# A change to a kernel

A Trainium2 kernel in raw Bass. Each change is traced through the code before it is run; then its result is given, and at the end why.

## The inputs

From the reference program:

~~~python
D_MODEL = 1024
BATCH = 1
SEQ = 256
DEPTH = 2
RET_HEADS = 4
RET_QK_DIM = 128
RET_V_DIM = 256
MLSTM_HEADS = 4
MLSTM_QK_DIM = 128
MLSTM_V_DIM = 256
CONV_WIDTH = 4
CHUNK = 128
D_FF = -(-8 * D_MODEL // (3 * 256)) * 256
ROPE_BASE = 10000.0
NORM_EPS = 1e-5
DEEPNORM_ALPHA = (2 * DEPTH) ** 0.25
DEEPNORM_BETA = (8 * DEPTH) ** -0.25
RET_QK = RET_HEADS * RET_QK_DIM
RET_V = RET_HEADS * RET_V_DIM
ML_QK = MLSTM_HEADS * MLSTM_QK_DIM
ML_V = MLSTM_HEADS * MLSTM_V_DIM
IN_SIZES = (RET_QK, RET_QK, RET_V, RET_V, 2 * ML_QK, ML_V, ML_V, MLSTM_HEADS, MLSTM_HEADS, D_MODEL, D_MODEL)
IN_BETA = (1.0, 1.0, DEEPNORM_BETA, 1.0, 1.0, DEEPNORM_BETA, 1.0, 1.0, 1.0, 1.0, 1.0)
IN_OFFSETS = tuple(int(o) for o in np.cumsum(IN_SIZES)[:-1])
D_IN = int(sum(IN_SIZES))
HEAD_DIM = 64
D_MIX = D_MODEL
N_HEADS_TOTAL = D_MIX // HEAD_DIM
N_HEADS_DIL = N_HEADS_TOTAL // 2
N_LRU_BLOCKS = N_HEADS_TOTAL // 4
N_HEADS_SB = N_HEADS_TOTAL // 4
W_DIL = N_HEADS_DIL * HEAD_DIM
def setup_inputs(seed=0):
    out = dict(first_inputs(seed))
    for name, value in second_inputs(seed + 1).items():
        if name != "x":
            out[name + "_2"] = value
    return out
def setup_inputs(seed=0):
    import zlib
    import numpy as np
    out = dict(_drawn_inputs(seed))
    spreads = {}
    factors = {'b_merge': 8.0,
     'conv_b': 8.0,
     'ret_norm_g': 8.0,
     'mlstm_norm_g': 8.0,
     'norm_gain_2': 4.582,
     'conv_b_2': 3.469,
     'gate_a_b_2': 33.561,
     'gate_x_b_2': 22.343}
    for name, (base, spread) in spreads.items():
        noise = np.random.default_rng([zlib.crc32(name.encode()), seed]).standard_normal(out[name].shape)
        drawn = base * np.exp(spread * noise) if base else spread * noise
        out[name] = __import__('jax').numpy.asarray(drawn.astype(out[name].dtype))
    for name, factor in factors.items():
        out[name] = (out[name] * factor).astype(out[name].dtype)
    return out
~~~

## The kernel

This version passes the check below. Parts that the changes do not touch are left out, as marked.

~~~python
from contextlib import ExitStack
import numpy as np
import concourse.bass as bass
from concourse import mybir
F32 = mybir.dt.float32
F32R = mybir.dt.float32r
ALU = mybir.AluOpType
ACT = mybir.ActivationFunctionType
AX = mybir.AxisListType
P = 128
S = 256
D = 1024
DEPTH = 2
H = 4
DV = 256
# ... lines 16 to 23 left out
LINE = 64
# ... lines 25 to 41 left out
def constants():
# ... lines 43 to 51 left out
    dec = np.where(rel[None] >= 0, np.exp(lg[:, None, None] * np.maximum(rel, 0)[None]), 0.0) * 128.0 ** -0.5
# ... lines 53 to 77 left out
def units_of(A):
    out = []
    def cols(w, c0, n, skew=0):
# ... lines 81 to 153 left out
def tables(units):
    at, end, half, n, h, u = {}, {}, {}, 0, 0, 0
    for l in range(DEPTH):
        for name in B1:
            at[name, l], n = n, n + 1
            u += 1 if name == "gate" else 5 if (name, l) == ("mv0", 0) else 6 if name in ("dn0", "dn1") else 2
            end[name, l] = u
            if name in ("out1", "ff0", "ff1", "dn1") or (l == 1 and name in ("mv0", "mv1")):
# ... lines 162 to 185 left out
def program(nc, A, out):
# ... lines 187 to 193 left out
    top = ExitStack()
    with top:
        def sb(name, shape, dt=F32, ctx=top):
            return ctx.enter_context(nc.sbuf_tensor(name, shape, dt))
        def sem(name):
            return top.enter_context(nc.semaphore(name))
        cst = sb("cst", [P, NCST])
        par = sb("par", [P, DEPTH, NPAR])
        pick = sb("pick", [P, 8], F32R)
        sb("gap_par", [P, 40])
        raw = [sb(f"raw{i}", [P, KU * 512]) for i in range(RAW)]
        wh = [sb(f"wh{i}", [P, KU * 512 + LINE], F32R) for i in range(RING)]
        wl = [sb(f"wl{i}", [P, KU * 512 + LINE], F32R) for i in range(RING)]
        X = sb("X", [P, 2, D])
        xh = sb("xh", [P, 8, S], F32R)
        xl = sb("xl", [P, 8, S], F32R)
        rows2 = sb("rows2", [P, D])
        small = sb("small", [P, 256])
        hb = sb("hb", [P, DEPTH, 16])
        ls = sb("ls", [P, 8, 4])
        areas = ExitStack()
        with areas:
            a1 = lambda n, s, d=F32: sb(n, s, d, areas)
            mqk = a1("mqk", [P, 8, S])
            mv = a1("mv", [P, 2, H, 258])
            a1("gap", [P, LINE - 16])
            rqT = a1("rqT", [P, H, S])
            rkT = a1("rkT", [P, H, S])
            rv = a1("rv", [P, 2, D])
            hml = a1("hml", [P, 2, D])
            hret = a1("hret", [P, 2, D])
            ga = a1("ga", [P, 8, S])
# ... lines 226 to 231 stand in the diff
            orh, orl = a2("orh", [P, 8, S]), a2("orl", [P, 8, S])
            mxh, mxl = a2("mxh", [P, 8, S]), a2("mxl", [P, 8, S])
        with ExitStack() as areas:
            a3 = lambda n, s, d=F32R: sb(n, s, d, areas)
            hdh, hdl = a3("hdh", [P, 22, S]), a3("hdl", [P, 22, S])
        with ExitStack() as areas:
            sb("pad1", [P, 14400], F32, areas)
            rows = sb("rows", [P, 2, D], F32, areas)
        with ExitStack() as areas:
            sb("pad3", [P, 14400 + 2 * S], F32, areas)
            msplit = sb("msplit", [P, S], F32R, areas)
        with ExitStack() as areas:
            a4 = lambda n, s, d=F32: sb(n, s, d, areas)
# ... lines 245 to 253 left out
            zz = a4("zz", [P, H, 384])
            tp = [a4(f"tp{i}", [P, 384]) for i in range(5)]
        with ExitStack() as areas:
            sb("pad6", [P, 14848], F32, areas)
            gw = sb("gw", [P, 4, P], F32, areas)
        with ExitStack() as areas:
            sb("pad2", [P, 4096], F32, areas)
            ee = sb("ee", [P, H, 384], F32, areas)
        with ExitStack() as areas:
            sb("pad4", [P, 4096], F32, areas)
            eel = sb("eel", [P, H, 384], F32R, areas)
            below, ones = sb("below", [P, P], F32R, areas), sb("ones", [P, P], F32R, areas)
            sb("pad5", [P, 256], F32, areas)
            eeh = sb("eeh", [P, H, 384], F32R, areas)
        ps = [top.enter_context(nc.psum_tensor(f"ps{i}", [P, 512], F32)) for i in range(8)]
        s_raw = [sem(f"s_raw{i}") for i in range(RAW)]
        s_first = [sem(f"s_first{u}") for u in range(HEAD)]
        s_hi, s_lo, s_used, s_half = sem("s_hi"), sem("s_lo"), sem("s_used"), sem("s_half")
        s_free = [sem(f"s_free{i}") for i in range(4)]
        s_fill = [sem(f"s_fill{i}") for i in range(4)]
        s_drain = [sem(f"s_drain{i}") for i in range(4)]
        s_cst, s_par, s_x, s_warm, s_gw, s_row, s_row2, s_out, s_last = (
            sem(n) for n in ("s_cst", "s_par", "s_x", "s_warm", "s_gw", "s_row", "s_row2", "s_out", "s_last"))
        s_xT = [sem(f"s_xT{q}") for q in range(3)]
        s_xh, s_xl, s_xn, s_rm = sem("s_xh"), sem("s_xl"), sem("s_xn"), sem("s_rm")
# ... lines 279 to 286 stand in the diff
            sem("s_mixed"), sem("s_mixh"), sem("s_mix"), sem("s_gate"), sem("s_ffm"), sem("s_hidh"), sem("s_hid"), sem("s_hbias"))
        s_rope, s_den, s_prob, s_silu, s_yraw, s_yh, s_y = (
            sem("s_rope"), sem("s_den"), sem("s_prob"), sem("s_silu"), sem("s_yraw"), sem("s_yh"), sem("s_y"))
        s_ln, s_tail, s_stick, s_conv2, s_lra, s_lre, s_lrv, s_lrs = (
            sem("s_ln"), sem("s_tail"), sem("s_stick"), sem("s_conv2"), sem("s_lra"), sem("s_lre"), sem("s_lrv"), sem("s_lrs"))
        def C(name, a=0, b=None, rows_=P):
            o, n = CST[name]
            return cst[0:rows_, o + a:o + (n if b is None else b)]
# ... lines 295 to 297 left out
        ident = C("ident")
# ... lines 299 to 301 left out
        tok_half = lambda t: slice(P * t, P * t + P)
        col_half = lambda c: slice(512 * c, 512 * c + 512)
        def main(name, l):
            g = AT[name, l]
            return ps[2 * (g % 2)], ps[2 * (g % 2) + 1]
# ... lines 307 to 333 left out
        negM, tri = C("negm"), C("ptri")
        dall = hret[:, :, :].rearrange("p t c -> p (t c)")
        dd_of = lambda h: dall[:, 384 * h:384 * h + 384]
# ... lines 337 to 350 left out
        early = rv[:, :, :].rearrange("p t c -> p (t c)"), hret[:, :, :].rearrange("p t c -> p (t c)")
# ... lines 352 to 356 left out
        def sync(sp):
            for u in range(NU):
# ... lines 359 to 370 left out
                if u == 7:
                    sp.dma_start(cst[:, :], A["cst"]).then_inc(s_cst, 16)
                if u == 18:
                    sp.dma_start(X[:, :, :], A["x"].rearrange("(t p) c -> p t c", p=P)).then_inc(s_x, 16)
            for t in range(2):
                for c in range(2):
# ... lines 377 to 380 left out
                    sp.dma_start(out[P * t:P * t + P, col_half(c)], xn(t)[:, col_half(c)]).then_inc(s_out, 16)
            sp.wait_ge(s_out, 64)
        def gpsimd(pool):
            def power(o, in_, n, before, v, after):
                pool.wait_ge(before, v)
                pool.tensor_tensor(o, in_, C("mhalf", 0, n), ALU.pow).then_inc(after, 1)
# ... lines 387 to 390 left out
            pool.wait_ge(s_cst, 16)
# ... lines 392 to 417 left out
        def tensor(pe):
# ... lines 419 to 424 left out
            def mm(o, a, b, start):
                return pe.matmul(o, a, b, start=start, stop=False, skip_group_check=True)
# ... lines 427 to 525 left out
            def pair(a, b, l, ready, after, third, fifth):
                unit = [take() for _ in range(3)]
                for t in range(2):
                    bank = open_bank(a, l, t)
                    half_k(t, bank, xh, xl, ready, 0, unit[0], False)
                    half_k(t, bank, xh, xl, ready, KU, unit[1], True)
                    if t == 1:
                        third()
                    half_k(t, open_bank(b, l, t), xh, xl, ready, 0, unit[2], False, after if t == 0 else None)
                last = take()
                for t in range(2):
                    half_k(t, main(b, l)[t], xh, xl, ready, KU, last, True)
                    if t == 0:
                        fifth()
            def turn_x(l, tag, t, v, src, seen, q):
                bank, fill = open_aux(f"{tag}{t}{q}", l)
                pe.wait_ge(seen, v + 2 * t + q + 1)
                for g in range(4):
                    r = pe.transpose(bank[:, tok_half(g)], src[:, P * (4 * q + g):P * (4 * q + g) + P], ident)
                r.then_inc(fill, 1)
            def gate(l):
# ... lines 547 to 549 left out
                for k in range(nk):
                    both = wh[u % RING][:, P * k:P * k + P]
                    mm(bank[:, 0:S], both, xh[:, k, :], k == 0)
                    r = mm(bank[:, 0:S], both, xl[:, k, :], False)
                r.then_inc(s_used, 1)
            def gate_turn(l):
                bank, fill = open_aux("gt", l)
                if l == 0:
                    pe.wait_ge(s_cst, 16)
                main_done("gate", l, 0)
                for t in range(2):
                    r = mm(bank[:, 8 * t:8 * t + 8], g8[:, tok_half(t)], C("fold"), t == 0)
                r.then_inc(fill, 1)
            def gate_sums(l):
                bank, fill = open_aux("gm", l)
                pe.wait_ge(s_logf, l + 1)
                for t in range(2):
                    mm(bank[:, tok_half(t)], irep[:, tok_half(t)], ident, t == 0)
                mm(bank[:, 0:S], frep[:, 0:P], tri, False)
                mm(bank[:, P:S], frep[:, P:S], tri[:, 0:P], False).then_inc(fill, 1)
                bank, fill = open_aux("gb", l)
                mm(bank[:, 0:4], tri[:, 0:P], fcol[:, 0, :], True)
                mm(bank[:, 4:8], tri[:, P:S], fcol[:, 0, :], False)
                mm(bank[:, 4:8], tri[:, 0:P], fcol[:, 1, :], False).then_inc(fill, 1)
            def gate_floor(l):
                bank = aux("gb", l)[0]
                pe.wait_ge(s_gcol, l + 1)
                for t in range(2):
                    r = mm(bank[:, 4 * t:4 * t + 4], msplit[:, tok_half(t)], pick[:, 0:4], False)
# ... lines 579 to 582 left out
            def ml_scores(l, h):
                bank, fill = open_aux(f"s{h}", l)
                pe.wait_ge(s_mqk, l + 1)
                mm(bank[:, 0:S], mqk[:, 4 + h, 0:P], mqk[:, h, :], True)
                mm(bank[:, S:S + P], mqk[:, 4 + h, P:S], mqk[:, h, P:S], False).then_inc(fill, 1)
            def ml_values(l, h, t):
                bank, fill = open_aux(f"v{h}{t}", l)
                if t == 0:
                    aux_done(f"s{h}", l)
                if h == 0 and t == 0:
                    main_done("mv1", l, 0)
# ... lines 594 to 600 stand in the diff
                if h == 0:
                    pe.wait_ge(s_rot, 4 * l + 4)
                mm(bank[:, 0:S], rkT[:, h, 0:P], rqT[:, h, :], True)
                mm(bank[:, S:S + P], rkT[:, h, P:S], rqT[:, h, P:S], False).then_inc(fill, 1)
            def ret_values(l, h):
                bank, fill = open_aux(f"rp{h}", l)
# ... lines 607 to 616 stand in the diff
                if kp == 0:
                    pe.wait_ge(s_gated, seen)
                for k2 in range(2):
                    for t in range(2):
                        k = 2 * kp + k2
                        r = pe.transpose(bank[:, S * k2 + P * t:S * k2 + P * t + P], src[:, t, tok_half(k)], ident)
                r.then_inc(fill, 1)
# ... lines 624 to 641 left out
            def hidden_turn(l, j, t):
                bank, fill = open_aux(f"f{j}{t}", l)
                main_done(f"ff{j}", l, t)
                for k in range(2):
                    r = pe.transpose(bank[:, tok_half(k)], tmp[2 + t][:, tok_half(k)], ident)
# ... lines 647 to 654 left out
            nothing = lambda: None
            pe.wait_ge(s_warm, 1)
            for n in range(5):
                mm(ps[7][:, 0:S], gb[:, 0, 0:P], gb[:, 0, :], n == 0)
            for l in range(DEPTH):
                xw = x_whole(2 * l)
                one = lambda name, lh, ll, ready, mode, nu=2: group(SIDE1, steps, name, l, nu, lh, ll, ready, mode)
                if l == 0:
                    one("mv0", xh, xl, xw, "tok", 5)
                    one("mv1", xh, xl, xw, "tok")
                else:
                    pair("mv0", "mv1", l, x_part(2), lambda q: turn_x(0, "xb", 1, 4, X[:, 1, :], s_xn, q), nothing, nothing)
                gate(l)
                one("mqk0", xh, xl, xw, "col")
                one("mqk1", xh, xl, xw, "col")
                for name in ("rv0", "rv1"):
# ... lines 671 to 681 left out
                pair("ff0", "ff1", l, x_part(2 * l + 1), lambda q: turn_x(l, "xa", 1, 8 * l, X[:, 1, :], s_xn, q),
# ... lines 683 to 698 left out
            def dil_scores(l, pr):
# ... lines 700 to 702 left out
                for hh in range(2):
# ... lines 704 to 706 left out
                    mm(bank[:, P:P + S], q_[:, P:S], k_[:, :], False).then_inc(fill, 1)
# ... lines 708 to 725 left out
            def stick_scores(l, g):
                for h in (2 * g, 2 * g + 1):
# ... lines 728 to 734 left out
                    mm(bank[:, S:S + P], k_[:, P:S], q_[:, P:S], False).then_inc(fill, 1)
# ... lines 736 to 828 left out
            for l in range(DEPTH):
                tag, at = ("xb", 1) if l == 0 else ("2x", 0)
                one = lambda name, mode: group(SIDE2, steps2, name, l, 2, xh, xl, x_whole(4 + l), mode)
                pair("q", "k", l, x_part(4 + l), lambda q: turn_x(at, tag, 1, 4 * l, xn(1), s_rm, q), nothing, nothing)
# ... lines 833 to 837 left out
                project(l, nothing if l == DEPTH - 1 else lambda: [turn_x(0, "2x", 0, 4, xn(0), s_rm, q) for q in range(2)])
            assert use == NU
        def scalar(act):
# ... lines 841 to 846 left out
            def highs(upto):
                nonlocal high
                while high < min(upto, NU):
# ... lines 850 to 854 left out
                    if units[u][1] == 8:
                        hi, _, src = gate_columns_of(u)
                        act.activation(hi, src, ACT.Copy).then_inc(s_hi, 1)
                    else:
                        act.activation(stretch(wh, u, 0, m), source(u)[:, 0:m], ACT.Copy).then_inc(s_hi, 1)
# ... lines 860 to 863 left out
            def own(r):
                nonlocal count
                count += 1
                r.then_inc(s_act, 1)
                act.wait_ge(s_act, count)
            def main_full(name, l, t=1):
                act.wait_ge(*done(name, l, t))
            def freed_by(name, l, t):
                return freed(name, l, t)[0]
# ... lines 873 to 884 left out
            def split_x(tag, l, t, v):
                for q in range(2):
                    bank, fill, drained, n = aux(f"{tag}{t}{q}", l)
                    act.wait_ge(fill, n + 1)
                    act.activation(xh[:, 4 * q:4 * q + 4, tok_half(t)], bank[:, :].rearrange("p (k t) -> p k t", k=4), ACT.Copy).then_inc(s_xh, 1)
            def nle():
                act.preload_act_table_set("natural_log_exp_and_others")
            def exp_set():
# ... lines 893 to 900 stand in the diff
            def floor_of_max(l):
                act.wait_ge(s_gbias, l + 1)
                bank, _, drained, _ = aux("gb", l)
                act.activation(gcol[:, 1, :, :], bank[:, 0:8].rearrange("p (t h) -> p t h", t=2), ACT.Exp).then_inc(drained, 1)
            def decay(l, h):
                _, _, drained, n = aux(f"d{h}", l)
                act.wait_ge(drained, n + 1)
                act.activation(dd_of(h), dd_of(h), ACT.Exp).then_inc(s_dec, 1)
            def conv_bias(l, i, j):
                if j == 0:
                    name, o0 = f"mqk{i}", PAR["convw"][0] + 16 * i
                    main_full(name, l)
                    banks = main(name, l)
# ... lines 914 to 916 left out
                    r.then_inc(s_conv, 1)
            def silu_qk(l):
                act.preload_act_table_set("silu_and_others")
                free, v = freed("mqk1", l, 1)
                act.wait_ge(free, v + 1)
                act.activation(mqk[:, :, :], mqk[:, :, :], ACT.Silu).then_inc(s_mqk, 1)
            def ml_values(l, h, t):
                bank, _, drained, _ = aux(f"v{h}{t}", l)
                k = 2 * h + t
                act.wait_ge(s_vstat, 8 * l + k + 1)
                act.activation(small[:, 160 + k:161 + k], bank[:, 256:257], ACT.Abs)
                act.activation(hml[:, t, DV * h:DV * h + DV], bank[:, 0:256], ACT.Copy).then_inc(drained, 1)
# ... lines 929 to 935 stand in the diff
                    bank = main("r" + which, l)[b]
                    if which == "k":
                        act.wait_ge(s_rot, 4 * l + b + 1)
                    act.activation(tmp[3 + b][0:64, :], bank[64:P, :], ACT.Copy)
                    act.activation(tmp[3 + b][64:P, :], bank[0:64, :], ACT.Copy).then_inc(s_swap, 1)
            def ret_values(l, h):
                bank, _, drained, _ = aux(f"rp{h}", l)
                act.wait_ge(s_rstat, 4 * l + h + 1)
                act.activation(hret[:, :, DV * h:DV * h + DV], bank[:, :].rearrange("p (t d) -> p t d", t=2), ACT.Copy).then_inc(drained, 1)
            def merge_gate(l, dst, name, b0, o0):
                main_full(name, l)
                banks = main(name, l)
                if l == 0:
                    act.wait_ge(s_hbias, 1)
                for j in range(4):
                    r = act.activation(dst[:, b0 + j, :], banks[j // 2][:, S * (j % 2):S * (j % 2) + S], ACT.Tanh,
                                       bias=hb[:, l, o0 + b0 + j:o0 + b0 + j + 1], scale=0.5)
                    if j % 2 == 1:
                        r.then_inc(freed_by(name, l, j // 2), 1)
            def out_gate(l, i):
                name = ("rg0", "rg1", "mo0", "mo1")[i]
                main_full(name, l)
                for t in range(2):
                    if i:
                        act.wait_ge(s_gated, 8 * l + 2 * (i - 1) + t + 1)
                    bank, free = main(name, l)[t], freed_by(name, l, t)
                    if i < 2:
                        act.activation(tmp[t][:, :], bank[:, :], ACT.Silu).then_inc(free, 1)
                    else:
                        act.activation(tmp[t][:, :], bank[:, :], ACT.Tanh, scale=0.5).then_inc(free, 1)
            def spread(l, tag, kp, dst, gain):
                bank, fill, _, n = aux(f"{tag}{kp}", l)
                act.wait_ge(fill, n + 1)
                for k2 in range(2):
                    k = 2 * kp + k2
                    r = act.activation(dst[:, k, :], bank[:, S * k2:S * k2 + S], ACT.Copy, scale=R(gain, l, k, k + 1))
                r.then_inc(s_sph, 1)
            def mix_high(l, c):
                act.wait_ge(s_mixed, 2 * l + c + 1)
                act.activation(mxh[:, 4 * c:4 * c + 4, :], ga[:, 4 * c:4 * c + 4, :], ACT.Copy).then_inc(s_mixh, 1)
            def first_ff(l, j, t):
# ... lines 977 to 980 left out
                act.activation(tmp[t][:, 0:256], main(f"ff{j}", l)[t][:, 0:256], ACT.Silu).then_inc(s_gate, 1)
            def hidden_turn(l, j, t):
                bank, fill, drained, n = aux(f"f{j}{t}", l)
                act.wait_ge(fill, n + 1)
                act.activation(hdh[:, 2 * j:2 * j + 2, tok_half(t)], bank[:, 0:256].rearrange("p (k t) -> p k t", k=2), ACT.Copy).then_inc(s_hidh, 1)
            def hidden(l, j):
                name = f"ff{j}"
                main_full(name, l)
                a_, b_ = tmp[(2 * j) % 4], tmp[(2 * j + 1) % 4]
                if j >= 4:
                    act.wait_ge(s_hid, 9 * l + j - 3)
                act.activation(a_[:, :], main(name, l)[0][:, :], ACT.Silu).then_inc(freed_by(name, l, 0), 1)
                free, v = freed(name, l, 1)
                act.wait_ge(free, v + 1)
                act.activation(hdh[:, 2 * j:2 * j + 2, :].rearrange("p k t -> p (k t)"), b_[:, :], ACT.Copy).then_inc(s_hidh, 1)
            def squares(t, ready, value, rest):
                act.wait_ge(ready, value)
                act.activation(rest, X[:, t, 0:512], ACT.Square, scale=D ** -0.5, accum_out=st6[:, t, 0, 0:1]).then_inc(s_sq, 1)
# ... lines 999 to 1010 left out
            def pair(ev_a, ev_b, l, after, third, fifth):
                take(3)
                highs(use - 3 + RING)
                ev_a(0)
                after()
                ev_a(1)
                highs(use - 1 + RING)
                third()
                take()
                highs(use - 1 + RING)
                ev_b(0)
                fifth()
                ev_b(1)
            nle()
            for q, (k0, n) in enumerate(FIRST):
                act.wait_ge(s_xT[q], 16)
                act.activation(xh[:, k0:k0 + n, :], xT[:, k0:k0 + n, :], ACT.Copy).then_inc(s_xh, (1, 1, 2)[q])
# ... lines 1028 to 1034 left out
            nothing = lambda: None
# ... lines 1036 to 1074 left out
            def copy_q(l, t):
                main_full("q", l, t)
                act.activation(qk2[:, t, 0:8, :], main("q", l)[t][:, :].rearrange("p (h d) -> p h d", h=8), ACT.Copy,
                               scale=-0.125).then_inc(freed_by("q", l, t), 1)
            def copy_k(l, t):
                main_full("k", l, t)
                act.activation(qk2[:, t, 8:16, :], main("k", l)[t][:, :].rearrange("p (h d) -> p h d", h=8), ACT.Copy).then_inc(freed_by("k", l, t), 1)
            def rope_turn(l, c):
                for t in range(2):
                    bank, fill, drained, n = aux(f"2r{c}{t}", l)
                    act.wait_ge(fill, n + 1)
                    act.activation(qkT[:, 4 * c:4 * c + 4, tok_half(t)], bank[:, :].rearrange("p (g c) -> p g c", g=4), ACT.Copy).then_inc(drained, 1)
# ... lines 1087 to 1095 left out
            def dil_turn(l, pr):
                for hh in range(2):
                    bank, fill, drained, n = aux(f"2T{2 * pr + hh}", l)
                    act.wait_ge(fill, n + 1)
                    act.activation(probT[hh], bank[:, 0:384], ACT.Copy).then_inc(drained, 1)
            def y_high(k):
                act.activation(yh[:, k, :], sg2[:, k, :], ACT.Copy).then_inc(s_yh, 1)
# ... lines 1103 to 1106 left out
            def copy_av(l):
                main_full("av", l)
                for t in range(2):
                    act.activation(av[:, t, :], main("av", l)[t][:, :], ACT.Copy).then_inc(freed_by("av", l, t), 1)
# ... lines 1111 to 1116 left out
            def copy_cqk(l):
                main_full("cqk", l)
                for b in range(2):
                    act.activation(cqk[:, 2 * b:2 * b + 2, :].rearrange("p k t -> p (k t)"), main("cqk", l)[b][:, :], ACT.Copy).then_inc(
# ... lines 1121 to 1128 left out
            def stick_log(l):
                nle()
                for g in range(2):
                    act.activation(fe[g], fe[g], ACT.Ln, bias=C("ptri", 255, 256)).then_inc(s_ln, 1)
# ... lines 1133 to 1174 left out
            def stick_gate(l):
                main_full("cvg", l)
                bv, bg = main("cvg", l)
                act.activation(cv[:, :, :], bv[:, :].rearrange("p (t c) -> p t c", t=2), ACT.Copy).then_inc(freed_by("cvg", l, 0), 1)
# ... lines 1179 to 1182 left out
            for l in range(DEPTH):
# ... lines 1184 to 1203 left out
                for t in range(2):
# ... lines 1205 to 1210 left out
                    if end_of_all(l, t):
                        act.wait_ge(s_last, 1)
                        act.wait_ge(s_rms, 6)
                        act.activation(xn(t)[:, 0:512], xn(t)[:, 0:512], ACT.Copy, scale=rsd[:, t:t + 1]).then_inc(s_last, 1)
        def vector(dve):
# ... lines 1216 to 1222 left out
            def lows(upto):
                nonlocal low
                while low < min(upto, limit, NU):
# ... lines 1226 to 1229 left out
                    if n == 8:
                        hi, lo, src = gate_columns_of(u)
                        dve.tensor_tensor(lo, src, f32(hi), ALU.subtract).then_inc(s_lo, 2)
                    else:
                        dve.tensor_tensor(stretch(wl, u, a, nk * n), source(u)[:, a:nk * n], f32(stretch(wh, u, a, nk * n)),
                                          ALU.subtract).then_inc(s_lo, 1 if a else 2)
                    low += 1
            def first_half_low():
                nonlocal halved, limit
                u = low
                if u < high:
# ... lines 1241 to 1243 left out
                    dve.tensor_tensor(stretch(wl, u, 0, m), source(u)[:, 0:m], f32(stretch(wh, u, 0, m)), ALU.subtract).then_inc(s_lo, 1)
# ... lines 1245 to 1253 left out
            def own(r):
                nonlocal count
                count += 1
                r.then_inc(s_vec, 1)
                return count
            def after(n):
                dve.wait_ge(s_vec, n)
            def main_full(name, l, t=1):
                dve.wait_ge(*done(name, l, t))
            def freed_by(name, l, t):
                return freed(name, l, t)[0]
# ... lines 1265 to 1285 left out
            def log_series(f, e_, z, z2, s_, v, part):
                if part == 0:
                    dve.wait_ge(s_exp, v)
                    after(own(dve.tensor_scalar(z, e_, 2.0, None, ALU.add)))
# ... lines 1290 to 1292 left out
                    after(own(dve.tensor_scalar(s_, z2, 2.0 / 15, 2.0 / 13, ALU.mult, ALU.add)))
                for n in (11, 9) if part == 0 else (7, 5, 3):
                    after(own(dve.tensor_tensor(s_, s_, z2, ALU.mult)))
                    after(own(dve.tensor_scalar(s_, s_, 2.0 / n, None, ALU.add)))
                if part == 1:
                    after(own(dve.tensor_tensor(s_, s_, z2, ALU.mult)))
                    after(own(dve.tensor_scalar(s_, s_, 2.0, None, ALU.add)))
                    after(own(dve.tensor_tensor(s_, s_, z, ALU.mult)))
                    after(own(dve.scalar_tensor_tensor(out=f, in0=f, scalar=0.0, in1=s_, op0=ALU.min, op1=ALU.subtract)))
            def split_x(tag, l, t, v):
                for q in range(2):
                    bank, drained = aux_full(f"{tag}{t}{q}", l)
                    dve.wait_ge(s_xh, 4 * v + 2 * t + q + 1)
                    hi, lo = xh[:, 4 * q:4 * q + 4, tok_half(t)], xl[:, 4 * q:4 * q + 4, tok_half(t)]
                    dve.tensor_tensor(lo, bank[:, :].rearrange("p (k t) -> p k t", k=4), f32(hi), ALU.subtract).then_inc(drained, 1)
# ... lines 1308 to 1317 left out
            def running_max(l):
                bank, drained = aux_full("gm", l)
                after(own(dve.tensor_tensor_scan(mrow, bank[:, 0:S], C("negm"), 0.0, ALU.max, ALU.max)))
                after(own(dve.tensor_copy(msplit[:, :], mrow)))
                dve.tensor_tensor(msplit[64:P, :], mrow[64:P], f32(msplit[64:P, :]), ALU.subtract).then_inc(drained, 1)
                if l == 0:
                    own(dve.tensor_copy(pick[:, 0:4], C("pick")))
                bank, _ = aux_full("gb", l)
                dve.tensor_tensor(gcol[:, 0, :, :], icol, bank[:, 0:8].rearrange("p (t h) -> p t h", t=2), ALU.add).then_inc(s_gcol, 1)
            def decay(l, h):
                bank, drained = aux_full(f"d{h}", l)
                dve.wait_ge(s_gcol, l + 1)
                dd = dd_of(h)
                dve.scalar_tensor_tensor(out=dd[:, 0:S], in0=bank[:, 0:S], scalar=gcol[:, 0, 0, h:h + 1], in1=negM, op0=ALU.add, op1=ALU.min)
                dve.scalar_tensor_tensor(out=dd[:, S:S + P], in0=bank[:, P:S], scalar=gcol[:, 0, 1, h:h + 1], in1=negM[:, 0:P],
                                         op0=ALU.add, op1=ALU.min).then_inc(drained, 1)
            def conv_tap(l, i, j):
# ... lines 1335 to 1337 left out
                if j == 1:
                    dve.wait_ge(s_conv, 2 * l + i + 1)
                else:
                    after(count)
                for m in range(4):
                    o, x_ = mqk[:, 4 * i + m, s:S], main(name, l)[m // 2][:, S * (m % 2):S * (m % 2) + S - s]
                    r = dve.scalar_tensor_tensor(out=o, in0=x_, scalar=par[:, l, o0 + 4 * m + tap:o0 + 4 * m + tap + 1], in1=o,
                                                 op0=ALU.mult, op1=ALU.add)
                    if j == 3 and m % 2 == 1:
# ... lines 1347 to 1357 stand in the diff
                dve.bn_stats(small[:, 96 + 6 * k:102 + 6 * k], bank[:, 0:256]).then_inc(s_vstat, 1)
            def ml_variance(l):
                dve.wait_ge(s_vstat, 8 * l + 8)
                for k in range(8):
                    r = dve.bn_aggr(mva[:, k, :], small[:, 96 + 6 * k:102 + 6 * k])
                own(r)
                _, _, drained, n = aux("v31", l)
# ... lines 1365 to 1370 left out
                dve.tensor_scalar(mstd, mstd, LN_EPS, None, ALU.add).then_inc(s_mvar, 1)
            def ml_normal(l):
                dve.wait_ge(s_mstd, l + 1)
                after(own(dve.scalar_tensor_tensor(out=mstd, in0=mstd, scalar=0.5, in1=den8, op0=ALU.mult, op1=ALU.mult)))
                after(own(dve.scalar_tensor_tensor(out=mneg, in0=mva[:, :, 0], scalar=-1.0, in1=mstd, op0=ALU.mult, op1=ALU.mult)))
                for k in range(8):
                    o = hml[:, k % 2, DV * (k // 2):DV * (k // 2) + DV]
                    r = dve.tensor_scalar(o, o, mstd[:, k:k + 1], mneg[:, k:k + 1], ALU.mult, ALU.add)
                own(r)
            def rotate(l, which):
                name, dst = "r" + which, rqT if which == "q" else rkT
                cos, sin = (C(n).unsqueeze(1).broadcast_to([P, 2, S]) for n in ("cosr", "sinr"))
                for b in range(2):
                    o, other = dst[:, 2 * b:2 * b + 2, :], tmp[3 + b][:, :].rearrange("p (h t) -> p h t", h=2)
                    dve.wait_ge(s_swap, 4 * l + 2 * (which == "k") + b + 1)
                    dve.tensor_tensor(o, main(name, l)[b][:, :].rearrange("p (h t) -> p h t", h=2), cos, ALU.mult).then_inc(freed_by(name, l, b), 1)
                    after(own(dve.tensor_tensor(other, other, sin, ALU.mult)))
                    main_done(name, l, b)
# ... lines 1389 to 1397 stand in the diff
                    k = 2 * h + t
                    r = dve.bn_stats(small[:, 184 + 6 * k:190 + 6 * k], bank[:, DV * t:DV * t + DV])
                r.then_inc(s_rstat, 1)
            def ret_variance(l):
                dve.wait_ge(s_rstat, 4 * l + 4)
                for k in range(8):
                    r = dve.bn_aggr(rva[:, k, :], small[:, 184 + 6 * k:190 + 6 * k])
                after(own(r))
                dve.tensor_scalar(rstd8, rva[:, :, 1], LN_EPS, None, ALU.add).then_inc(s_rvar, 1)
            def ret_normal(l):
# ... lines 1408 to 1411 left out
                for k in range(8):
                    o = hret[:, k % 2, DV * (k // 2):DV * (k // 2) + DV]
                    r = dve.tensor_scalar(o, o, rstd8[:, k:k + 1], rneg[:, k:k + 1], ALU.mult, ALU.add)
                own(r)
            def out_gate(l, i):
                name = ("rg0", "rg1", "mo0", "mo1")[i]
                for t in range(2):
# ... lines 1419 to 1421 left out
                    o = (hret if i < 2 else hml)[:, t, col_half(i % 2)]
                    if i < 2:
                        dve.tensor_tensor(o, o, tmp[t][:, :], ALU.mult).then_inc(s_gated, 1)
                    else:
                        dve.scalar_tensor_tensor(out=o, in0=tmp[t][:, :], scalar=1.0, in1=o, op0=ALU.add, op1=ALU.mult).then_inc(s_gated, 1)
            def spread(l, tag, kp, hi, lo, gain, v):
                bank, drained = aux_full(f"{tag}{kp}", l)
                dve.wait_ge(s_sph, v)
                for k2 in range(2):
                    k = 2 * kp + k2
                    r = dve.scalar_tensor_tensor(out=lo[:, k, :], in0=bank[:, S * k2:S * k2 + S], scalar=R(gain, l, k, k + 1),
                                                 in1=f32(hi)[:, k, :], op0=ALU.mult, op1=ALU.subtract)
                r.then_inc(drained, 1)
            def merge(l, name, dst, c):
                main_full(name, l)
                for b in range(2):
                    o = dst[:, 4 * c + 2 * b:4 * c + 2 * b + 2, :].rearrange("p k t -> p (k t)")
                    dve.scalar_tensor_tensor(out=o, in0=o, scalar=1.0, in1=main(name, l)[b][:, :], op0=ALU.add,
                                             op1=ALU.mult).then_inc(freed_by(name, l, b), 1)
                if dst is gb:
# ... lines 1442 to 1444 left out
                    dve.tensor_tensor(o, o, o2, ALU.add).then_inc(s_mixed, 1)
                    dve.wait_ge(s_mixh, 2 * l + c + 1)
                    dve.tensor_tensor(mxl[:, 4 * c:4 * c + 4, :], o, f32(mxh[:, 4 * c:4 * c + 4, :]), ALU.subtract).then_inc(s_mix, 1)
            def residual(l, name, t, c, a):
                main_full(name, l, t)
                o = X[:, t, col_half(c)]
                dve.scalar_tensor_tensor(out=o, in0=o, scalar=a, in1=main(name, l)[t][:, :], op0=ALU.mult, op1=ALU.add).then_inc(
                    freed_by(name, l, t), 1)
# ... lines 1453 to 1462 left out
            def square_sum(x_, start_, sum_):
                return dve.tensor_tensor_reduce(x_[0], x_[1], x_[1], 1.0 / D, start_, ALU.mult, ALU.add, sum_)
            def mean_square(t, n, x_ready):
# ... lines 1466 to 1468 left out
                dve.tensor_tensor(rsd[:, t:t + 1], st6[:, t, 0, 0:1], rsd[:, t:t + 1], ALU.add).then_inc(s_ms, 1)
# ... lines 1470 to 1494 left out
            def normal(l, name, t, a, eps, n):
# ... lines 1496 to 1499 left out
                dve.tensor_scalar(rsd[:, t:t + 1], mv2[:, t, 1:2], eps, None, ALU.add).then_inc(s_var, 1)
# ... lines 1501 to 1505 left out
                for c in range(2):
                    after(count - 1 + c)
                    o = X[:, t, col_half(c)]
                    dve.scalar_tensor_tensor(out=o, in0=o, scalar=rsd[:, t:t + 1], in1=rows[:, 1, col_half(c)], op0=ALU.mult,
                                             op1=ALU.add).then_inc(s_xn, 1)
                if n == 4:
                    mean_square(t, t + 1, lambda: dve.wait_ge(s_xn, 12 + 2 * t + 2))
            def first_ff(l, j, t):
# ... lines 1514 to 1517 left out
                dve.tensor_tensor(tmp[2 + t][:, 0:256], tmp[t][:, 0:256], main(name, l)[t][:, 256:512], ALU.mult).then_inc(freed_by(name, l, t), 1)
            def hidden_turn(l, j, t):
                bank, drained = aux_full(f"f{j}{t}", l)
                dve.wait_ge(s_hidh, 13 * l + 2 * j + t + 1)
                hi, lo = hdh[:, 2 * j:2 * j + 2, tok_half(t)], hdl[:, 2 * j:2 * j + 2, tok_half(t)]
                dve.tensor_tensor(lo, bank[:, 0:256].rearrange("p (k t) -> p k t", k=2), f32(hi), ALU.subtract).then_inc(drained, 1)
            def hidden(l, j):
# ... lines 1525 to 1528 left out
                dve.tensor_tensor(b_[:, :], a_[:, :], main(name, l)[1][:, :], ALU.mult).then_inc(freed_by(name, l, 1), 1)
                dve.wait_ge(s_hidh, 13 * l + j + 3)
                flat2 = lambda a: a[:, 2 * j:2 * j + 2, :].rearrange("p k t -> p (k t)")
                dve.tensor_tensor(flat2(hdl), b_[:, :], f32(flat2(hdh)), ALU.subtract).then_inc(s_hid, 1)
# ... lines 1533 to 1558 left out
            def pair(ev_a, ev_b, l, turn, third, fifth):
                for i in range(3):
                    take()
                    lows(high)
                    highs(use - 1 - i + RING)
                ev_a(0)
                lows(high)
                turn()
                lift()
                lows(high)
                ev_a(1)
                lows(high)
                highs(use - 1 + RING)
                third()
                lows(high)
                take()
                lows(high)
                highs(use - 1 + RING)
                ev_b(0)
                fifth()
                lows(high)
                ev_b(1)
                lows(high)
# ... lines 1582 to 1593 left out
            for q, (k0, n) in enumerate(FIRST):
                dve.wait_ge(s_xh, (1, 2, 4)[q])
                dve.tensor_tensor(xl[:, k0:k0 + n, :], xT[:, k0:k0 + n, :], f32(xh[:, k0:k0 + n, :]), ALU.subtract).then_inc(s_xl, (1, 1, 2)[q])
                raise_high((2, 3, 4)[q])
                lows((2, 3, 4)[q])
            steps = {
                "gt": gate_columns, "lam": lambda_log, "ls1": lambda l: log_series(f8, *w8, l + 2, 0), "ls2": forget_log, "scan": running_max, "d": decay,
                "conv": conv_tap, "s": ml_scores, "v": ml_values, "hm1": ml_variance, "hm2": ml_normal,
                "rs": ret_scores, "rp": ret_values, "rn1": ret_variance, "rn2": ret_normal,
                "or": lambda l, kp: spread(l, "or", kp, orh, orl, "retg", 8 * l + kp + 1),
                "om": lambda l, kp: spread(l, "om", kp, omh, oml, "mlg", 8 * l + kp + 5), "f": hidden_turn,
            }
# ... lines 1606 to 1625 stand in the diff
                    one(name)
                for i, name in enumerate(("rg0", "rg1", "mo0", "mo1")):
                    one(name, lambda: out_gate(l, i))
                for c in range(2):
                    one(f"yr{c}", lambda: merge(l, f"yr{c}", ga, c))
                for c in range(2):
                    one(f"ym{c}", lambda: merge(l, f"ym{c}", gb, c))
                one("out0", lambda: first_columns(l, "out0", 2 * ALPHA))
                by_half("out1", l, 0, 2, lambda t: normal(l, "out1", t, 2 * ALPHA, 4 * LN_EPS, 2 * l + 1), lambda: split_x("xa", l, 0, 2 * l + 1))
                pair(lambda t: first_ff(l, 0, t), lambda t: first_ff(l, 1, t), l, lambda: split_x("xa", l, 1, 2 * l + 1),
# ... lines 1636 to 1639 left out
                by_half("dn1", l, 4 - l, 2 + l, lambda t: normal(l, "dn1", t, ALPHA, LN_EPS, 2 * l + 2), lambda: split_x("xb", l, 0, 2 * l + 2))
            def rope(l):
                main_done("k", l, 1)
                x1, x2 = qk2[:, :, :, 0:8], qk2[:, :, :, 8:16]
                c_ = C("c2").rearrange("p (t c) -> p t c", t=2).unsqueeze(2).broadcast_to([P, 2, 16, 8])
                s_ = C("s2").rearrange("p (t c) -> p t c", t=2).unsqueeze(2).broadcast_to([P, 2, 16, 8])
# ... lines 1646 to 1650 left out
                dve.tensor_tensor(x1, q4[0], q4[1], ALU.subtract)
                dve.tensor_tensor(x2, q4[2], q4[3], ALU.add).then_inc(s_rope, 1)
            def dil_scores(l, pr):
                for h in (2 * pr, 2 * pr + 1):
                    bank, drained = aux_full(f"2S{h}", l)
                    for t, (a, z) in enumerate(spans):
                        r = dve.tensor_tensor_reduce(tp[h % 4][:, a:z], bank[:, a:z], C("lnc", a, z), 1.0, 3.0e38, ALU.add, ALU.min,
# ... lines 1658 to 1666 left out
            def y_out(l, k, src, raised):
# ... lines 1668 to 1670 left out
                dve.tensor_tensor(yl[:, k, :], v, f32(yh[:, k, :]), ALU.subtract).then_inc(s_y, 1)
# ... lines 1672 to 1674 left out
            def silu_end(l, name, b, k, n):
                dve.wait_ge(s_silu, 4 * l + n)
                v = sg2[:, k:k + 2, :].rearrange("p k t -> p (k t)")
                dve.scalar_tensor_tensor(out=v, in0=v, scalar=1.0, in1=main(name, l)[b][:, :], op0=ALU.add, op1=ALU.mult).then_inc(
                    freed_by(name, l, b), 1)
# ... lines 1680 to 1683 left out
            def stick_scores(l, g):
                for h in (2 * g, 2 * g + 1):
                    bank, drained = aux_full(f"2c{h}", l)
                    dve.scalar_tensor_tensor(out=zz[:, h, :], in0=bank[:, 0:384], scalar=0.125, in1=C("negs"), op0=ALU.mult,
                                             op1=ALU.add).then_inc(drained, 1)
            def stick_tail(l, g):
                dve.wait_ge(s_ln, 2 * l + g + 1)
                hi, lo = ([a[:, 2 * g:2 * g + 2, :].rearrange("p h c -> p (h c)") for a in (eeh, eel)])
# ... lines 1692 to 1696 left out
                dve.tensor_tensor(lo, fe[g], f32(hi), ALU.subtract).then_inc(s_tail, 1)
            def stick_sums(l, g):
                for h in (2 * g, 2 * g + 1):
                    bank, drained = aux_full(f"2k{h}", l)
                    dve.tensor_tensor(zz[:, h, :], zz[:, h, :], bank[:, 0:384], ALU.subtract).then_inc(drained, 1)
# ... lines 1702 to 1704 left out
            def lru_in(l):
# ... lines 1706 to 1714 left out
                r.then_inc(freed_by("b", l, 0), 1)
# ... lines 1716 to 1830 left out
~~~

## The check

Each version is built for the chip and then run in the instruction-level simulator with its race detector on. The run must end, and the outputs must be finite and agree with the reference within bounds. A version can fail by a data race, a semaphore race, a deadlock, NaN or inf, wrong values, a read of memory that it has not written, or a refusal by the build. The simulator fills memory that was never written with NaN and refuses most reads of bytes that still belong to an earlier tile.

## Change 1, to the kernel above

~~~diff
--- before.py
+++ after.py
@@ -226,6 +226,20 @@
             gb = a1("gb", [P, 8, S])
             tmp = [a1(f"tmp{i}", [P, 512]) for i in range(5)]
         with ExitStack() as areas:
+            sb("pad7", [P, 2048], F32, areas)
+            mvh = sb("mvh", [P, 2, H, 258], F32R, areas)
+            sb("pad8", [P, LINE - 16], F32, areas)
+            ddh = sb("ddh", [P, H, 512], F32R, areas)
+            rvh = sb("rvh", [P, 2, D], F32R, areas)
+            sb("pad9", [P, 2048], F32, areas)
+            ddl = sb("ddl", [P, H, 384], F32R, areas)
+            sb("pad10", [P, 512], F32, areas)
+            mvl = sb("mvl", [P, 2, H, DV], F32R, areas)
+            rvl = sb("rvl", [P, 2, D], F32R, areas)
+            rdh = [sb(f"rdh{i}", [P, 512], F32R, areas) for i in range(2)]
+            sb("pad11", [P, 512], F32, areas)
+            rdl = [sb(f"rdl{i}", [P, 512], F32R, areas) for i in range(2)]
+        with ExitStack() as areas:
             a2 = lambda n, s, d=F32R: sb(n, s, d, areas)
             omh, oml = a2("omh", [P, 8, S]), a2("oml", [P, 8, S])
             a2("pad", [P, LINE])
@@ -279,8 +293,8 @@
         s_var, s_rstd, s_sq, s_ms, s_rms = sem("s_var"), sem("s_rstd"), sem("s_sq"), sem("s_ms"), sem("s_rms")
         s_vec, s_act = sem("s_vec"), sem("s_act")
         s_abs, s_exp, s_logf, s_gcol, s_gbias = sem("s_abs"), sem("s_exp"), sem("s_logf"), sem("s_gcol"), sem("s_gbias")
-        s_dec, s_conv, s_mqk, s_vstat, s_mvar, s_mstd = (
-            sem("s_dec"), sem("s_conv"), sem("s_mqk"), sem("s_vstat"), sem("s_mvar"), sem("s_mstd"))
+        s_mvh, s_rvh, s_dec, s_conv, s_mqk, s_vstat, s_mvar, s_mstd = (
+            sem("s_mvh"), sem("s_rvh"), sem("s_dec"), sem("s_conv"), sem("s_mqk"), sem("s_vstat"), sem("s_mvar"), sem("s_mstd"))
         s_swap, s_rot, s_rstat, s_rvar, s_rsd, s_gated, s_sph = (
             sem("s_swap"), sem("s_rot"), sem("s_rstat"), sem("s_rvar"), sem("s_rsd"), sem("s_gated"), sem("s_sph"))
         s_mixed, s_mixh, s_mix, s_gate, s_ffm, s_hidh, s_hid, s_hbias = (
@@ -594,7 +608,9 @@
                     main_done("mv1", l, 1)
                 for s in range(t + 1):
                     o = P * t if s == 0 else S
-                    r = pe.matmul(bank[:, 0:257], dd_of(h)[:, o:o + P], mv[:, s, h, 0:257], start=(s == 0), stop=(s == t))
+                    mm(bank[:, 0:258], ddh[:, h, o:o + P], mvh[:, s, h, :], s == 0)
+                    mm(bank[:, 0:258], ddl[:, h, o:o + P], mvh[:, s, h, :], False)
+                    r = mm(bank[:, 0:DV], ddh[:, h, o:o + P], mvl[:, s, h, :], False)
                 r.then_inc(fill, 1)
             def ret_scores(l, h):
                 bank, fill = open_aux(f"rs{h}", l)
@@ -607,10 +623,14 @@
                 aux_done(f"rs{h}", l)
                 if h == 0:
                     main_done("rv1", l, 1)
+                hi, lo, cols = rdh[h % 2], rdl[h % 2], slice(DV * h, DV * h + DV)
                 for t in range(2):
                     for s in range(t + 1):
                         o = P * t if s == 0 else S
-                        r = mm(bank[:, DV * t:DV * t + DV], tmp[3 + h % 2][:, o:o + P], rv[:, s, DV * h:DV * h + DV], t == 0)
+                        out_ = bank[:, DV * t:DV * t + DV]
+                        mm(out_, hi[:, o:o + P], rvh[:, s, cols], t == 0)
+                        mm(out_, lo[:, o:o + P], rvh[:, s, cols], False)
+                        r = mm(out_, hi[:, o:o + P], rvl[:, s, cols], False)
                 r.then_inc(fill, 1)
             def turn_gated(l, tag, kp, src, seen):
                 bank, fill = open_aux(f"{tag}{kp}", l)
@@ -893,8 +913,8 @@
                 act.preload_act_table_set("exp_and_others")
             def copy_mv(l, t, c):
                 main_full(f"mv{c}", l, t)
-                act.activation(mv[:, t, 2 * c:2 * c + 2, 0:256], main(f"mv{c}", l)[t][:, :].rearrange("p (h d) -> p h d", h=2),
-                               ACT.Copy).then_inc(freed_by(f"mv{c}", l, t), 1)
+                act.activation(mvh[:, t, 2 * c:2 * c + 2, 0:DV], main(f"mv{c}", l)[t][:, :].rearrange("p (h d) -> p h d", h=2),
+                               ACT.Copy).then_inc(s_mvh, 1)
             def exp_of_abs(v):
                 act.wait_ge(s_abs, v)
                 act.activation(ls[:, 1, :] if v == 1 else small[:, 96:104], ls[:, 1, :] if v == 1 else small[:, 96:104], ACT.Exp).then_inc(s_exp, 1)
@@ -929,7 +949,7 @@
             def copy_rv(l, c):
                 main_full(f"rv{c}", l)
                 for t in range(2):
-                    act.activation(rv[:, t, col_half(c)], main(f"rv{c}", l)[t][:, :], ACT.Copy).then_inc(freed_by(f"rv{c}", l, t), 1)
+                    act.activation(rvh[:, t, col_half(c)], main(f"rv{c}", l)[t][:, :], ACT.Copy).then_inc(s_rvh, 1)
             def swap(l, which):
                 main_full("r" + which, l)
                 for b in range(2):
@@ -1347,11 +1367,26 @@
                         r.then_inc(freed_by(name, l, m // 2), 1)
                 if j < 3:
                     own(r)
+            def mv_low(l, t, c):
+                dve.wait_ge(s_mvh, 4 * l + 2 * c + t + 1)
+                cols = slice(2 * c, 2 * c + 2)
+                dve.tensor_tensor(mvl[:, t, cols, :], main(f"mv{c}", l)[t][:, :].rearrange("p (h d) -> p h d", h=2),
+                                  f32(mvh[:, t, cols, 0:DV]), ALU.subtract).then_inc(freed_by(f"mv{c}", l, t), 1)
+            def rv_low(l, c):
+                if c == 0:
+                    dve.wait_ge(s_cst, 16)
+                    dve.tensor_scalar(mvh[:, :, :, DV:DV + 2], C("ident", 0, 16).rearrange("p (t h c) -> p t h c", t=2, h=H), 0.0, 1.0, ALU.mult, ALU.add)
+                for t in range(2):
+                    dve.wait_ge(s_rvh, 4 * l + 2 * c + t + 1)
+                    dve.tensor_tensor(rvl[:, t, col_half(c)], main(f"rv{c}", l)[t][:, :], f32(rvh[:, t, col_half(c)]),
+                                      ALU.subtract).then_inc(freed_by(f"rv{c}", l, t), 1)
             def ml_scores(l, h):
                 bank, drained = aux_full(f"s{h}", l)
                 dve.wait_ge(s_dec, 4 * l + h + 1)
-                dve.scalar_tensor_tensor(out=dd_of(h), in0=bank[:, 0:384], scalar=128.0 ** -0.5, in1=dd_of(h), op0=ALU.mult,
-                                         op1=ALU.mult).then_inc(drained, 1)
+                dd, hi = dd_of(h), ddh[:, h, 0:384]
+                after(own(dve.scalar_tensor_tensor(out=dd, in0=bank[:, 0:384], scalar=128.0 ** -0.5, in1=dd, op0=ALU.mult, op1=ALU.mult)))
+                after(own(dve.tensor_copy(hi, dd)))
+                dve.tensor_tensor(ddl[:, h, :], dd, f32(hi), ALU.subtract).then_inc(drained, 1)
             def ml_values(l, h, t):
                 bank, _ = aux_full(f"v{h}{t}", l)
                 k = 2 * h + t
@@ -1389,9 +1424,11 @@
                     dve.tensor_tensor(o, o, other, ALU.add).then_inc(s_rot, 1)
             def ret_scores(l, h):
                 bank, drained = aux_full(f"rs{h}", l)
-                dd, dec = tmp[3 + h % 2], C("dec", S * h, S * h + S)
+                dd, dec, hi = tmp[3 + h % 2][:, 0:384], C("dec", S * h, S * h + S), rdh[h % 2][:, 0:384]
                 dve.tensor_tensor(dd[:, 0:S], bank[:, 0:S], dec, ALU.mult)
-                dve.tensor_tensor(dd[:, S:S + P], bank[:, S:S + P], dec[:, 0:P], ALU.mult).then_inc(drained, 1)
+                after(own(dve.tensor_tensor(dd[:, S:S + P], bank[:, S:S + P], dec[:, 0:P], ALU.mult)))
+                after(own(dve.tensor_copy(hi, dd)))
+                dve.tensor_tensor(rdl[h % 2][:, 0:384], dd, f32(hi), ALU.subtract).then_inc(drained, 1)
             def ret_values(l, h):
                 bank, _ = aux_full(f"rp{h}", l)
                 for t in range(2):
@@ -1606,20 +1643,21 @@
             nothing = lambda *_: None
             for l in range(DEPTH):
                 one = lambda name, evac=None, nu=2: group(SIDE1, name, l, nu, evac)
-                dve.memset(mv[:, :, :, 256:258], 1.0)
                 if l == 0:
-                    one("mv0", None, 5)
-                    one("mv1")
+                    one("mv0", lambda: [mv_low(l, t, 0) for t in range(2)], 5)
+                    one("mv1", lambda: [mv_low(l, t, 1) for t in range(2)])
                     before_layers()
                 else:
-                    pair(nothing, nothing, l, lambda: split_x("xb", 0, 1, 2), nothing, nothing)
+                    pair(lambda t: mv_low(l, t, 0), lambda t: mv_low(l, t, 1), l, lambda: split_x("xb", 0, 1, 2), nothing, nothing)
                 take()
                 lows(high)
                 highs(use - 1 + RING)
                 main_full("gate", l)
                 dve.tensor_scalar(g8, main("gate", l)[0][:, 0:S], R("bif", l), None, ALU.add).then_inc(freed_by("gate", l, 0), 1)
-                for name in ("mqk0", "mqk1", "rv0", "rv1"):
+                for name in ("mqk0", "mqk1"):
                     one(name)
+                for c in range(2):
+                    one(f"rv{c}", lambda: rv_low(l, c))
                 one("rq", lambda: rotate(l, "q"))
                 one("rk", lambda: rotate(l, "k"))
                 for name in ("ga0", "ga1", "gb0", "gb1"):
~~~

### Trace

1. Hunks in order.
- Areas: a new overlay with `mvh, ddh, rvh, ddl, mvl, rvl, rdh[2], rdl[2]`.
- Semaphores `s_mvh`, `s_rvh` are added.
- PE `ml_values`: three F32R matmuls per `s` replace one fp32 matmul.
- PE `ret_values`: the same, on `rdh`/`rdl`/`rvh`/`rvl`.
- ACT `copy_mv` and `copy_rv` write `mvh`/`rvh` and increment the new semaphores instead of freeing the bank.
- DVE gains `mv_low` and `rv_low`; `ml_scores` and `ret_scores` split their results.
- DVE main loop: the memset of `mv[..., 256:258]` goes, evacuations for mv0, mv1, rv0, rv1 come.

2. Layout in fp32 columns from the area's start. Old: mqk 0-2048, mv 2048-4112, gap to 4160, rqT to 5184, rkT to 6208, rv to 8256, hml to 10304, hret to 12352, ga to 14400, gb to 16448, tmp0..4 to 19008. New: mvh 2048-4112 on mv, ddh 4160-6208 on rqT+rkT, rvh 6208-8256 on rv, ddl 10304-11840 on the start of hret, mvl 12352-14400 on ga, rvl 14400-16448 on gb, rdh on tmp0 and tmp1, pad11 on tmp2, rdl on tmp3 and tmp4, ending at 19008. Same end, so no growth.

3. Are the in-place overlays sound? `dd_of(h)` is hret columns 384h to 384h+384; `ddl[:, h, :]` is exactly those columns. `dve.tensor_tensor(ddl[:, h, :], dd, f32(hi), ALU.subtract)` therefore writes each element over its own input at the same address. An fp32 `tensor_tensor` runs at 1x by the Trainium skill's VectorE page, so no half-way port split applies. `rdl[h % 2][:, 0:384]` on `tmp[3 + h % 2][:, 0:384]` is identical in form. Both are exact overlays.

4. Same-engine read-after-write in the splits. The VectorE page says its pipeline flush does not make such a read safe. `ml_scores`: `after(own(...))` after the product, again after the copy to `hi`, then the subtract. `ret_scores`: the first product has no increment, the second has; the wait on the second covers the first, since this engine's queue is strict FIFO. Every dependent read has a wait ahead of it.

5. ml_values operands. h=0,t=0: s=0, o=0. t=1: s=0, o=128; s=1, o=256. The highest stationary column is 384, so ddh columns 384-511, never written, are never read. Output `bank[:, 0:258]` is 1032 bytes, inside one 2 KiB bank; the moving side is 258 long in `mvh[:, s, h, :]`. First matmul start=True at s=0 clears the bank's bits and overwrites 0:258; the two later ones add, the third only onto 0:256. Column 256 gets hi+lo times one, the full row sum. Both operands are F32R each time. The sum is hi·hi + lo·hi + hi·lo, dropping lo·lo only, so precision stays close to fp32.

6. ret_values flags. t=0,s=0: start=True once, on the hi·hi product, clearing the bits of the bank. t=1 writes 256:512 with start False: bits clear there, so the first overwrites and the next five add. The previous form started at the same place.

7. Who writes mvh columns 256:258? Only `rv_low` with c==0: `0.0 * ident + 1.0`, 2·4·2 = 16 elements against `C("ident", 0, 16)`, behind `s_cst` 16. The input is a finite constant. Does it precede PE's first `ml_values`? PE has `aux_done(f"s{h}", l)` at t==0, raised by DVE's `ml_scores(l, 0)`, which is later on DVE than the ones only if that step stands after rv0's evacuation. `ml_scores` on PE needs `s_mqk`, which ACT raises after mqk1's last tap frees its bank. The taps of mqk1 can start only after the mqk1 group, hence fall at rv0 at the earliest, scores after them. SIDE1 itself is left out. The printed lines contradict nothing here.

8. Readiness of mvh, mvl, rvh, rvl for PE. `main_done("mv1", l, 0)` and `(l, 1)` now wait for DVE's increment after mvl. DVE had waited `s_mvh` first, so ACT's mvh write is covered, and mv0's lows are earlier on DVE. rv: `main_done("rv1", l, 1)` comes likewise after both halves. ACT and DVE reads of one PSUM bank do not overlap: DVE reads after ACT's increment for that same bank. The order is transitive.

9. Counts. s_mvh: ACT order c0t0, c0t1, c1t0, c1t1 gives 1,2,3,4 in layer 0 and 5..8 in layer 1; DVE waits 4l+2c+t+1. s_rvh: 1..4, 5..8 the same. Each has one incrementing engine. Bank frees: one increment per bank use, moved from ACT to DVE; the gate and mqk banks were already freed by DVE.

10. Can the new DVE waits close a cycle? In layer 1's `pair`, DVE's `ev_a(0)` waits for ACT's `ev_a(0)`, which waits for PE's half of mv0. DVE has run `lows(high)` for three units before it. ACT's `after()` stands behind `ev_a(0)` and DVE's `turn()` behind its own, the same order that `first_ff` has. For rv0, ACT's earlier steps wait on DVE steps of the same side list, which stand before DVE's evacuation if the lists mirror; `group`'s body is left out. No cycle shows.

11. Lifetimes of overlaid memory. ddh on rqT/rkT: `rotate` overwrites rqT at rq, so heads 0 and 1 must be consumed by then, heads 2 and 3 by rk. DVE's `ml_values` waits for PE's fill before bn_stats, so any such step ahead of `rotate` on DVE closes it; SIDE1's placement is not shown. mvl on ga and rvl on gb must be dead before the Tanh writes at ga0 and gb0, which wait for PE's completion of those groups; PE matmuls complete in order, so values issued earlier are finished.

12. rvl also covers msplit, at columns 14912-15168, hit by c=1, t=0. Its readers on PE are gate_floor and the omitted decay lines; DVE's own `decay` steps wait for those fills and stand ahead of `ml_scores`, which falls around rv1. Where g8, irep, frep and mrow lie is left out.

13. rdh on tmp0/tmp1: `out_gate` and the feed-forward write them in other phases; `swap` uses tmp3 and tmp4, consumed by `rotate` before `ret_scores`. Reuse of parity h%2 follows the old buffer's schedule.

14. Forecast: nothing printed fails. The riskiest new access is ddh lying on rqT/rkT, ordered by DVE's waits on the value banks' fills ahead of `rotate`, with the side table's placement as the remaining doubt; next is the late write of the ones, closed by `aux_done(f"s{h}", l)`. A pass is expected, a data race the alternative.

Verdict before the run: it passes the check (chance of passing: 70 in 100).

### Result

The version passed the check.

## Why change 1 passed

A near version read memory that it had not written, or went out of bounds:

~~~text
RuntimeError: Attempt to read data for sbuf tensor cst (id: 6) accessed memory that's uninitialized
~~~

From that version to this one:

~~~diff
--- before.py
+++ after.py
@@ -1374,4 +1374,7 @@
                                   f32(mvh[:, t, cols, 0:DV]), ALU.subtract).then_inc(freed_by(f"mv{c}", l, t), 1)
             def rv_low(l, c):
+                if c == 0:
+                    dve.wait_ge(s_cst, 16)
+                    dve.tensor_scalar(mvh[:, :, :, DV:DV + 2], C("ident", 0, 16).rearrange("p (t h c) -> p t h c", t=2, h=H), 0.0, 1.0, ALU.mult, ALU.add)
                 for t in range(2):
                     dve.wait_ge(s_rvh, 4 * l + 2 * c + t + 1)
@@ -1641,5 +1644,4 @@
             for l in range(DEPTH):
                 one = lambda name, evac=None, nu=2: group(SIDE1, name, l, nu, evac)
-                dve.tensor_scalar(mvh[:, :, :, DV:DV + 2], C("ident", 0, 16).rearrange("p (t h c) -> p t h c", t=2, h=H), 0.0, 1.0, ALU.mult, ALU.add)
                 if l == 0:
                     one("mv0", lambda: [mv_low(l, t, 0) for t in range(2)], 5)
~~~

The easiest place to break was the replacement for `dve.memset(mv[:, :, :, 256:258], 1.0)`. The ones in `mvh[:, :, :, DV:DV + 2]` are now computed from `C("ident", 0, 16)`, so a write that needed no input gained one: `cst`. The sync queue loads `cst` only at `u == 7`, and a DMA has landed only when its semaphore has its full 16.

The near version issued the `tensor_scalar` at the top of `for l in range(DEPTH)`, with no wait on `s_cst` beside it. Its message names `cst` as uninitialized, which fits a read ahead of the load. Multiplying by 0.0 does not remove the read.

This version moves the line into `rv_low` under `if c == 0:` and puts `dve.wait_ge(s_cst, 16)` in front. The deciding rule, that unwritten memory may as a rule not be read, comes from the message and the stated check.

The pass shows that the ones are still early enough in the simulator; the printed lines give only part of that order: PE's `ml_values` waits on `aux_done(f"s{h}", l)`, and `ml_scores` depends on `s_mqk`. The exact order rests on the left-out `SIDE1`. The values themselves are safe, because `mv_low` and `rv_low` free a bank only after the low part is written, behind `s_mvh` or `s_rvh`.

The trace in hindsight. The forecast was right. Step 7 decided it by noting that the ones read a finite constant "behind `s_cst` 16", which is the line the near version lacked. It spent its doubt on whether the ones come too late, not on the load of `cst`, and step 14 ranked the `ddh` overlay as riskier. The overlay sums of step 2 (end at 19008), the five adds of step 6 and the counts of step 9 recount correctly. Steps 7, 10, 11, 12 and 13 rested in part on left-out lines: `SIDE1`, the body of `group`, the places of `g8` and `mrow`, and the old schedule. The pass settles those doubts for the simulator only; the chip was not run.

To carry over. When a constant fill such as a memset is replaced by arithmetic on a loaded table, check that the same engine waits for the table's DMA before that instruction, itself or through another engine that has waited, and that the fill still precedes its first reader. A VectorE multiply by zero is still a read.
